# A change to a kernel

A Trainium2 kernel in Tile. Each change is traced through the code before it is run; then its result is given, and at the end why.

## The inputs

From the reference program:

~~~python
D_MODEL = 1024
BATCH = 1
SEQ = 512
DEPTH = 1
CHUNK = 64
N_HEADS = 16
N_KV_HEADS = 4
HEAD_DIM = 64
WINDOW = 128
WINDOW_CHUNKS = WINDOW // CHUNK
N_BUCKETS = 32
MAX_DISTANCE = 128
LRU_WIDTH = D_MODEL
LRU_BLOCKS = 16
LRU_BLOCK = LRU_WIDTH // LRU_BLOCKS
CONV_WIDTH = 4
LRU_C = 8.0
D_FF = 2816
RMS_EPS = 1e-6
Q_W = N_HEADS * HEAD_DIM
KV_W = N_KV_HEADS * HEAD_DIM
IN_W = Q_W + 2 * KV_W + 2 * LRU_WIDTH
N_BRANCHES = 2
NEG_INF = -1e30
kernel_name = "hybrid_rglru_swa_sink_macaron"
_drawn_inputs = setup_inputs
def setup_inputs(seed: int = 0) -> dict:
    key = jax.random.key(seed)
    ks = jax.random.split(key, 32)
    f32 = jnp.float32
    L, D = DEPTH, D_MODEL
    def nrm(k, shape, scale):
        return jax.random.normal(k, shape, f32) * scale
    def gain(k):
        return 1.0 + 0.05 * jax.random.normal(k, (L, D), f32)
    a0 = jax.random.uniform(ks[10], (L, LRU_WIDTH), f32, 0.9, 0.999)
    return {
        "x": jax.random.normal(ks[0], (BATCH, SEQ, D), f32),
        "ffn1_pre_g": gain(ks[1]),
        "ffn1_w1": nrm(ks[2], (L, D, D_FF), D ** -0.5),
        "ffn1_w3": nrm(ks[3], (L, D, D_FF), D ** -0.5),
        "ffn1_w2": nrm(ks[4], (L, D_FF, D), D_FF ** -0.5),
        "ffn1_post_g": gain(ks[5]),
        "mix_pre_g": gain(ks[6]),
        "w_in": nrm(ks[7], (L, D, IN_W), D ** -0.5),
        "conv_w": nrm(ks[8], (L, CONV_WIDTH, LRU_WIDTH), CONV_WIDTH ** -0.5),
        "conv_b": nrm(ks[9], (L, LRU_WIDTH), 0.02),
        "rg_a_w": nrm(ks[11], (L, LRU_BLOCKS, LRU_BLOCK, LRU_BLOCK), LRU_BLOCK ** -0.5),
        "rg_a_b": nrm(ks[12], (L, LRU_WIDTH), 0.1),
        "rg_x_w": nrm(ks[13], (L, LRU_BLOCKS, LRU_BLOCK, LRU_BLOCK), LRU_BLOCK ** -0.5),
        "rg_x_b": nrm(ks[14], (L, LRU_WIDTH), 0.1),
        "lru_lambda": jnp.log(a0) - jnp.log1p(-a0),
        "w_lru_out": nrm(ks[15], (L, LRU_WIDTH, D), LRU_WIDTH ** -0.5),
        "attn_sinks": nrm(ks[16], (L, N_HEADS), 0.5),
        "rel_bias": nrm(ks[17], (N_BUCKETS, N_HEADS), 0.5),
        "w_attn_out": nrm(ks[18], (L, Q_W, D), Q_W ** -0.5),
        "w_gate": nrm(ks[19], (L, D, N_BRANCHES * D), D ** -0.5),
        "b_gate": nrm(ks[20], (L, N_BRANCHES * D), 0.1),
        "w_o": nrm(ks[21], (L, D, D), D ** -0.5),
        "mix_post_g": gain(ks[22]),
        "ffn2_pre_g": gain(ks[23]),
        "ffn2_w1": nrm(ks[24], (L, D, D_FF), D ** -0.5),
        "ffn2_w3": nrm(ks[25], (L, D, D_FF), D ** -0.5),
        "ffn2_w2": nrm(ks[26], (L, D_FF, D), D_FF ** -0.5),
        "ffn2_post_g": gain(ks[27]),
    }
def setup_inputs(seed=0):
    import zlib
    import numpy as np
    out = dict(_drawn_inputs(seed))
    spreads = {}
    factors = {'rg_a_b': 3.773, 'attn_sinks': 8.0, 'ffn2_post_g': 3.935}
    for name, (base, spread) in spreads.items():
        noise = np.random.default_rng([zlib.crc32(name.encode()), seed]).standard_normal(out[name].shape)
        drawn = base * np.exp(spread * noise) if base else spread * noise
        out[name] = __import__('jax').numpy.asarray(drawn.astype(out[name].dtype))
    for name, factor in factors.items():
        out[name] = (out[name] * factor).astype(out[name].dtype)
    return out
~~~

## The kernel

This version passes the check below. Parts that the changes do not touch are left out, as marked.

~~~python
from contextlib import ExitStack
import numpy as np
import concourse.bass as bass
import concourse.tile as tile
from concourse import mybir
from concourse._compat import with_exitstack
from concourse.masks import make_identity
F32 = mybir.dt.float32
F32R = mybir.dt.float32r
AF = mybir.ActivationFunctionType
ALU = mybir.AluOpType
P = 128
SEQ = 512
D = 1024
KT = D // P
D_FF = 2816
FT = D_FF // P
NT = SEQ // P
N_HEADS = 16
# ... lines 20 to 22 left out
EPS = 1e-6
# ... lines 24 to 40 left out
def hybrid_layer(ctx: ExitStack, tc: tile.TileContext, a: dict, out: bass.AP):
    nc = tc.nc
    act, dve, pool, pe, sp = nc.scalar, nc.vector, nc.gpsimd, nc.tensor, nc.sync
    cp = ctx.enter_context(tc.tile_pool(name="cp", bufs=1))
    sm = ctx.enter_context(tc.tile_pool(name="sm", bufs=4))
    sb = ctx.enter_context(tc.tile_pool(name="sb", bufs=NSLOT))
    pp = ctx.enter_context(tc.tile_pool(name="pp", bufs=8, space=bass.MemoryType.PSUM))
    uid = [0]
    def slot(shape, dt=F32, name="s"):
        uid[0] += 1
        return sb.tile(shape, dt, tag="slot", name=f"{name}_{uid[0]}")
    def bank(name="ps"):
        uid[0] += 1
        return pp.tile([P, 512], F32, tag="ps", name=f"{name}_{uid[0]}")
    def small(w, name="m", bufs=4):
        uid[0] += 1
        return sm.tile([P, w], F32, tag=f"sm{w}", name=f"{name}_{uid[0]}", bufs={1: 11, 4: 12}.get(w, bufs))
    def f32(ap):
        return ap.bitcast(F32)
    ident = cp.tile([P, P], F32, name="ident")
    vec = cp.tile([P, V_N], F32, name="vec")
# ... lines 62 to 65 left out
    veps = cp.tile([P, NT], F32, name="veps")
# ... lines 67 to 70 left out
    h_scr = tc.dram_tile([NT, P, D], F32, name="h_scr")
    def h_load(src):
        for t in range(NT):
            h[t] = slot([P, D], name="h")
            sp.dma_start(out=h[t], in_=src[t])
    order = []
    def want(name, tiles):
        order.extend((name, i) for i in tiles)
    paired = set()
    def want_ffn(na, nb, n):
        for i in range(n):
            order.extend([(na, i), (nb, i)])
        for i in range(n, FT, 2):
# ... lines 84 to 86 left out
    want("w2a", TAIL_A)
    order += [("xr", i) for i in range(8)]
    order += [("wg", i) for i in range(8)]
    order += [("wk", 0), ("wk", 1), ("wv", 0), ("wv", 1)]
    order += [("wq", 0), ("wq", 1)]
    paired.update(range(len(order), len(order) + 8))
    order += [("xg", i) for i in range(8)]
    att_units = [("wq", 2), ("lru", 0), ("wq", 3), ("lru", 1), ("wq", 4), ("wq", 5), ("lru", 2), ("lru", 3)]
    att_units += [("wq", 6), ("lru", 4), ("wq", 7), ("lru", 5), ("lru", 6), ("lru", 7)]
    att_units += [("wg", i) for i in range(8, WGP)]
    order += att_units
# ... lines 98 to 104 stand in the diff
    raws, pairs = {}, {}
    loaded = set()
    def dma_one(k):
        if k not in loaded:
            nm, i = order[k]
            if order[k] in BY_CAST:
                raws[k] = slot([P, D], F32R, name="whi")
                pool.dma_start(out=raws[k], in_=a[nm][i * P : (i + 1) * P, :])
            else:
                raws[k] = slot([P, D], name=f"raw_{nm}{i}")
                sp.dma_start(out=raws[k], in_=a[nm][i * P : (i + 1) * P, :])
            loaded.add(k)
    def dma_to(n):
        while st["dma"] < min(n, len(order)):
            dma_one(st["dma"])
            st["dma"] += 1
    def split_dma(r, src, shape=(P, D), hi=None):
        lo = slot(list(shape), F32R, name="wlo")
        if hi is None:
            hi = slot(list(shape), F32R, name="whi")
            act.activation(hi, r, AF.Copy)
        act.activation(lo, r, AF.Copy, scale=-1.0)
        pool.dma_start(out=lo, in_=src, accum_op=ALU.add)
        return hi, lo
    def cast_split(k):
        assert k == st["split"]
        dma_to(k + 1)
        pairs[k] = hi, lo = raws.pop(k), slot([P, D], F32R, name="wlo")
        act.activation(lo, f32(hi), AF.Copy, scale=-1.0)
        nm, i = order[k]
        pool.dma_start(out=lo, in_=a[nm][i * P : (i + 1) * P, :], accum_op=ALU.add)
        st["split"] += 1
    def split_to(n):
        while st["split"] < min(n, len(order)) and st["split"] not in paired:
            k = st["split"]
            dma_to(k + 1)
            r = raws.pop(k)
            if order[k] in BY_DMA:
                nm, i = order[k]
                pairs[k] = split_dma(r, a[nm][i * P : (i + 1) * P, :])
            else:
                hi = slot([P, D], F32R, name="whi")
                lo = slot([P, D], F32R, name="wlo")
                if order[k] in BY_POOL:
                    pool.tensor_copy(hi, r)
                else:
                    act.activation(hi, r, AF.Copy)
                dve.tensor_tensor(out=lo, in0=r, in1=f32(hi), op=ALU.subtract)
                pairs[k] = (hi, lo)
            st["split"] += 1
    def get(nm, i, ahead=2, rawahead=3):
        k = st["get"]
        assert order[k] == (nm, i), (order[k], nm, i)
        dma_to(k + 1 + ahead)
        split_to(k + 1 + ahead)
        dma_to(st["split"] + rawahead)
        st["get"] += 1
        return pairs.pop(k)
    due = []
    now = [0]
    def later(n, fn, rank=1):
        uid[0] += 1
        due.append((now[0] + n, rank, uid[0], fn))
    def point(flush=False):
        now[0] += 1
        while True:
            first = min((d[0] for d in due), default=None)
# ... lines 172 to 176 left out
    def split2(hi, lo, src):
        act.activation(hi, src, AF.Copy)
        dve.tensor_tensor(out=lo, in0=src, in1=f32(hi), op=ALU.subtract)
    def mm_feat(ps, w, c0=0, c1=SEQ, xh=None, xl=None, ks=range(KT)):
# ... lines 181 to 192 left out
        ps = bank("f")
        mm_feat(ps, w, **kw)
        return ps
    def mm_tok(acc, x, t, w, first, last, ns=(0, 1), skip=False):
        wh, wl = w
        c = slice(t * P, (t + 1) * P)
        for n in ns:
            s = slice(n * 512, (n + 1) * 512)
            pe.matmul(acc[n], x[:, 0, c], wh[:, s], start=first, stop=False, skip_group_check=skip)
            pe.matmul(acc[n], x[:, 0, c], wl[:, s], start=False, stop=False, skip_group_check=skip)
            pe.matmul(acc[n], x[:, 1, c], wh[:, s], start=False, stop=last, skip_group_check=skip)
    NEWT = -0.5 * D**0.5
    class Rstd2:
        def first(self, ss, eps=D * EPS):
            self.b, self.v, self.r, self.e, self.r2 = (small(1, x) for x in ("b", "v", "r", "e", "r2"))
            dve.tensor_scalar(out=self.b, in0=ss[:, 0:1], scalar1=eps, scalar2=None, op0=ALU.add)
        def root(self, ss):
            act.activation(self.r, ss[:, 1:2], AF.Abs_reciprocal_sqrt, bias=self.b)
# ... lines 211 to 215 left out
    def rstd4(s4):
        v, r, e, r2 = (small(NT, x) for x in ("v", "r", "e", "r2"))
        dve.tensor_scalar(out=v, in0=s4, scalar1=D * EPS, scalar2=None, op0=ALU.add)
        act.activation(r, v, AF.Abs_reciprocal_sqrt)
        dve.tensor_tensor(out=e, in0=r, in1=r, op=ALU.mult)
        dve.tensor_tensor(out=e, in0=e, in1=v, op=ALU.mult)
        dve.scalar_tensor_tensor(out=r2, in0=e, scalar=-3.0, in1=r, op0=ALU.add, op1=ALU.mult)
        dve.tensor_scalar(out=veps, in0=v, scalar1=EPS, scalar2=None, op0=ALU.mult)
        return r2
    def bcast(name):
        t = slot([P, D], name=f"bc_{name}")
# ... lines 227 to 236 stand in the diff
            c, x, o = cs[n], acc[n], part and part[n]
            if o is not None:
                if x is not None:
                    dve.tensor_tensor(out=o, in0=x, in1=o, op=ALU.add)
                x = o
            act.activation(junk[:, c], x, AF.Square, accum_out=ss[:, j : j + 1])
            dve.scalar_tensor_tensor(out=fg[:, c], in0=x, scalar=scale, in1=gpost[:, c], op0=ALU.mult, op1=ALU.mult)
            if j:
                rs.root(ss)
            else:
                rs.first(ss, eps)
# ... lines 248 to 250 left out
        if last:
            cs = [slice(0, 512), slice(512, 768), slice(768, D)]
        for n, c in enumerate(cs):
            dve.scalar_tensor_tensor(out=dst[:, c], in0=fg[:, c], scalar=r, in1=h[t][:, c], op0=ALU.mult, op1=ALU.add)
            if after:
# ... lines 256 to 262 stand in the diff
            act.activation(junk[:, c], h[t][:, c], AF.Square, accum_out=ss[:, n : n + 1])
            if n:
                rs.first(ss)
                dve.tensor_tensor(out=hg[:, c], in0=h[t][:, c], in1=gpre[:, c], op=ALU.mult)
        post_norm(acc, t, gpost, scale * NEWT, h[t], half, eps=eps, mid=mid, part=part, ns=ns)
        ht = h[t]
        if spill:
            sp.dma_start(out=h_scr[t], in_=h.pop(t))
# ... lines 271 to 273 left out
        act.activation(hg[:, 512:], hg[:, 512:], AF.Copy, scale=r)
        return hg
    def transpose_mm(hg):
        banks = []
        for half in range(2):
# ... lines 279 to 282 left out
            banks.append(ps)
        return banks
    def transpose_out(banks, t, xf=None, parts=(0, 1)):
        c = slice(t * P, (t + 1) * P)
        for half, ps in enumerate(banks):
            ks = slice(half * 4, half * 4 + 4)
            v = ps.rearrange("p (k c) -> p k c", k=4)
            if 0 in parts:
                act.activation(uT[:, 0, ks, c], v, AF.Copy)
            if 1 in parts:
                dve.tensor_tensor(out=uT[:, 1, ks, c], in0=v, in1=f32(uT[:, 0, ks, c]), op=ALU.subtract)
        if xf:
            transpose_xf(banks, t, xf)
    def transpose_xf(banks, t, xf, halves=(0, 1)):
        for half in halves:
# ... lines 298 to 304 stand in the diff
        def accs(t):
            if t not in acc:
                acc[t] = [bank("acc"), bank("acc")]
            return acc[t]
        x_to = x_to or (lambda k: None)
        if not pre:
            both = min(2, F)
            for k in range(both):
                x_to(k + 1)
                w[k] = get(nm, k, ahead=both - k + 1)
            for tt in ((0, 1), (2, 3)):
                for k in range(both):
                    for t in tt:
                        mm_tok(accs(t), xs[k], t, w[k], k == 0, False)
                        if t % 2:
                            point()
            for k in range(both, F):
                x_to(k + 2)
                w[k] = get(nm, k, ahead=2 + (R - 2) * (k + 1) // F)
                for t in range(NT):
                    mm_tok(accs(t), xs[k], t, w[k], k == 0, False)
                    if t % 2:
                        point()
# ... lines 328 to 334 stand in the diff
                pool.tensor_scalar(out=g[1], in0=g[1], scalar1=NEWT, scalar2=None, op0=ALU.mult)
        def tails():
            for i, k in enumerate(tail):
                x_to(F + i + 1)
                w[k] = get(nm, k, ahead=max(0, len(tail) - 1 - i), rawahead=0 if pre else 2)
        def classical(t, n_):
            for k in tail:
                new = k == tail[0] and (t > 1 and n_ == 1 if pre else k == 0)
                mm_tok(accs(t), xs[k], t, w[k], new, k == tail[-1], (n_,), bool(pre))
        def norm(t, mid=None):
# ... lines 345 to 355 stand in the diff
            for u in range(5 * G):
                pre.step(u)
            tails()
            for t in range(2):
                acc[t] = [pre.bank["bc"][t], pre.bank["bx"][t]]
                for n_ in range(2):
                    classical(t, n_)
            pre.prep(5 * G + LEAD + 2)
            x_split(0)
            norm(0, lambda: x_split(1))
            pre.cap = 7 * G - 2
            for u in range(5 * G, 6 * G):
                pre.step(u)
            pre.cap = 7 * G
            for t in range(2, 4):
                acc[t] = [pre.bank["bu"][t - 2], bank("acc")]
                classical(t, 1)
            pre.prep(7 * G)
            pre.hid.eo.clear()
            x_split(2)
            norm(1)
            for u in range(6 * G, 7 * G):
                pre.step(u, (0,))
# ... lines 379 to 385 stand in the diff
            x_split(3)
            norm(2, lambda: [transpose_xf(trs[0], 0, xf), transpose_xf(trs[1], 1, xf, (0,))])
            transpose_xf(trs[1], 1, xf, (1,))
            for u in range(6 * G + 2, 7 * G):
                pre.step(u, (1,))
            classical(3, 0)
            pre.bank.clear()
        else:
            tails()
            vectors()
            split_to(st["get"] + len(first))
            dma_to(st["split"] + 2)
            for t in range(NT):
                for n_ in range(2):
                    classical(t, n_)
                if t == NT - 1:
# ... lines 402 to 404 left out
                if t == NT - 2:
                    transpose_out(trs[t - 1], t - 1)
                norm(t)
                if t == 1:
                    transpose_out(trs[t - 1], t - 1, xf)
        t = NT - 1
# ... lines 411 to 474 left out
    class Hidden:
        def __init__(self, seq, gs):
            self.seq, self.f, self.t, self.done, self.eo = seq, {}, {}, 0, {}
            self.single = [len(pq) == 1 for pq in gs]
            self.where = {b + odd: (g, odd, j) for g, pq in enumerate(gs) for j, b in enumerate(pq) for odd in range(2)}
        def place(self, f, own=None):
            if f in self.seq:
                return own
            g, odd, j = self.where[f]
            if g not in self.eo:
                if self.single[g]:
                    t = slot([P, 2, SEQ], name="hEO")
                    self.eo[g] = [t[:, 0:1, :], t[:, 1:2, :]]
                else:
                    self.eo[g] = [slot([P, 2, SEQ], name="hEO") for _ in range(2)]
            return self.eo[g][odd][:, j, :]
        def to(self, n):
            while self.done < min(n, len(self.seq)) and self.seq[self.done] in self.f:
                k = self.seq[self.done]
                hT = slot([P, 2, SEQ], F32R, name="hT")
                split2(hT[:, 0, :], hT[:, 1, :], self.f.pop(k))
                self.t[k] = hT
                self.done += 1
        def __getitem__(self, k):
            return self.t[k]
    class Halves:
        OPERANDS = {"m1": ("b11", 0, 0), "m2": ("b21", 1, 0), "m5": ("b12", 0, 1), "m6": ("b22", 0, 0), "m7": ("b11", 0, 1),
                    "m3": ("b22", 1, 0), "m4": ("b21", 1, 1)}
# ... lines 503 to 514 stand in the diff
            src, pq = a[self.nm], self.gs[i]
            row = (pq[0] + int(b[1]) - 1) * P
            step = (pq[-1] - pq[0]) * P * D or P * D
            return bass.AP(tensor=src.tensor, offset=src.offset + row * D + 512 * (int(b[2]) - 1), ap=[[D, P], [step, len(pq)], [1, 512]])
        def room(self, b, i):
            if len(self.gs[i]) == 2:
                return slot([P, 2, 512], name=f"raw_{self.nm}")
            key, j = (self.ROOM[b][0], i), self.ROOM[b][1]
            if key not in self.shared:
                self.shared[key] = slot([P, 2, 512], name=f"raw_{self.nm}")
            return self.shared[key][:, j : j + 1, :]
        def load(self, n):
            while self.loaded < min(n, len(self.loads)):
                b, i = self.loads[self.loaded]
                self.raw[b, i] = self.room(b, i)
                sp.dma_start(out=self.raw[b, i], in_=self.src(b, i))
                self.loaded += 1
        def x(self, i, odd, half):
            return self.hid.eo[i][odd][:, :, half * 256 : half * 256 + 256]
        def S(self, o, p, q, i, op=ALU.subtract):
            dve.tensor_tensor(out=self.x(i, *o), in0=self.x(i, *p), in1=self.x(i, *q), op=op)
        def T(self, o, q, i, room=None):
# ... lines 537 to 565 stand in the diff
                del self.raw["b11", i]
            elif m == "m4":
                del self.raw["b21", i]
                self.shared.pop((0, i), None)
        def prep(self, n, load=True):
            G = self.G
            while self.ready < min(n, self.cap):
                u = self.ready
                self.ready += 1
                m, i = self.names[u // G], u % G
                J = len(self.gs[i])
# ... lines 577 to 593 stand in the diff
                    n = u - self.again_at
                    self.again[n] = slot([P, 2, 512], name=f"raw_{self.nm}")[:, : len(self.gs[n]), :]
                    sp.dma_start(out=self.again[n], in_=self.src("b22", n))
                self.sums(m, i)
        def unit(self, u, ts=(0, 1)):
            m, i = self.names[u // self.G], u % self.G
# ... lines 600 to 603 left out
            hi, lo, xs = self.ops[u]
            if ts[-1] == 1:
                del self.ops[u]
            for j in range(len(self.gs[i])):
                for t in ts:
                    ps, c = self.bank[key][t], slice(t * P, (t + 1) * P)
                    pe.matmul(ps, xs[:, 0, j, c], hi[:, j, :], start=start and j == 0, stop=False, skip_group_check=True)
# ... lines 611 to 626 stand in the diff
        def step(self, u, ts=(0, 1)):
            self.prep(u + LEAD)
            for fn in self.hooks.get(u, ()):
# ... lines 630 to 636 stand in the diff
        hooks = {u: [] for u in range(7 * len(gs))}
        def tail_tile(n):
            hid.to(n + 1)
            split_to(st["get"] + n + 1)
        def h_back(t):
            h[t] = slot([P, D], name="h")
            sp.dma_start(out=h[t], in_=h_src(t))
        for at_, fn in zip(marks, (lambda n: dma_to(st["get"] + n + 1), tail_tile, h_back)):
            for n, u in enumerate(at_):
                hooks[u].append(lambda n=n, fn=fn: fn(n))
        half = Halves(nm, hid, hooks, gs, in_slots)
        pairs.more = lambda n: half.load(loads[n])
        ahead = lambda: half.prep(min(half.ready + 1, U_SLOTS))
        end = len(pairs.jobs) - 1
        late[end, 1], late[end, 2 if pairs.R is None else 3] = [ahead], [ahead]
        if pairs.R is None:
            late[end - 4, 1] = [lambda i=i: half.s1(i) for i in range(4)]
            late[end - 3, 1] = [lambda: half.load(3)]
            late[end - 2, 1] = [lambda i=i: half.t1(i) for i in range(2)]
            late[end - 1, 2] = [lambda: half.prep(1, False)]
            late[end, 1] = [lambda: half.t1(2)]
        else:
            late[5, 1].append(lambda: half.s1(0))
            late[9, 1].append(lambda: half.s1(1))
# ... lines 661 to 668 left out
    def last_gemm(nm, hid, half, gpost_name, scale):
        G, gpost = half.G, []
# ... lines 671 to 695 left out
    def mm_s(wa, x, ps, more=False, mark=True):
        wh, wl = wa
        for k in range(4):
            s = slice(k * P, (k + 1) * P)
            xh, xl = x(0, k), x(1, k)
            first = k == 0 and not more
# ... lines 702 to 706 left out
    class Pairs:
        def __init__(self, names, f0, f1, X, hid=None, R=None):
            self.R, self.more = R, None
            self.jobs = [(nm, f) for f in range(f0, f1, 2) for nm in names]
            self.na, self.X, self.hid = names[0], X, hid
            self.k0 = order.index((self.na, f0))
            self.w, self.c1, self.ready = {}, {}, set()
# ... lines 714 to 718 left out
        def prep(self, m, i, eng=None):
            if m >= len(self.jobs) or (m, i) in self.ready:
                return
            self.ready.add((m, i))
            k = self.k0 + 2 * m
            if i == 0:
                if k not in loaded or k + 1 not in loaded:
                    self.raws(m)
                s12, s34 = slot([P, 2 * QH], name="S12"), slot([P, 2 * QH], name="S34")
                self.w[m] = {"r": (raws.pop(k), raws.pop(k + 1)), "s": (s12, s34)}
            W = self.w[m]
            (ra, rb), (s12, s34) = W["r"], W["s"]
            a11, a12, a21, a22 = ra[:, :QH], ra[:, QH:], rb[:, :QH], rb[:, QH:]
            def both(src, w=2 * QH):
                hi = slot([P, w], F32R, name="whi")
                lo = slot([P, w], F32R, name="wlo")
                split2(hi, lo, src)
                return hi, lo
            def halves(p, a, b):
                W[a] = p[0][:, :QH], p[1][:, :QH]
                W[b] = p[0][:, QH:], p[1][:, QH:]
            def sums34(e):
                e.tensor_tensor(out=s34[:, QH:], in0=a12, in1=s12[:, QH:], op=ALU.subtract)
                e.tensor_tensor(out=s34[:, :QH], in0=a11, in1=a21, op=ALU.subtract)
            if i == 0:
                e = eng or pool
                e.tensor_tensor(out=s12[:, :QH], in0=a21, in1=a22, op=ALU.add)
                e.tensor_tensor(out=s12[:, QH:], in0=s12[:, :QH], in1=a11, op=ALU.subtract)
                if self.R is None:
                    sums34(e)
            elif i == 1:
                halves(both(ra), "a11", "a12")
            elif i == 2:
                if self.R is not None:
                    sums34(dve)
                halves(both(s12), "s1", "s2")
            elif i == 3:
                halves(both(s34), "s3", "s4")
            elif i == 4:
                t = slot([P, 2, QH], F32R, name="w22")
                split2(t[:, 0, :], t[:, 1, :], a22)
                W["a22"] = t[:, 0, :], t[:, 1, :]
            if all((m, x) in self.ready for x in range(5)):
                del W["r"], W["s"]
        def run(self, tail, hooks={}):
            X = self.X
# ... lines 765 to 767 left out
            for n, (nm, f) in enumerate(self.jobs):
                W = self.w.pop(n)
                first = nm == self.na
                tmp = slot([P, 4, 256], name="ct")
                q1, q5, u, v = (tmp[:, i, :] for i in range(4))
# ... lines 773 to 775 left out
                bu, bx, bc = (bank("c")[:, :256] for _ in range(3))
# ... lines 777 to 840 left out
    class GeluPairs(Pairs):
        def run(self, scans, yh, yl, tail, between):
# ... lines 843 to 848 left out
            for n, (nm, f) in enumerate(self.jobs):
                W = self.w.pop(n)
                tmp = slot([P, 4, 256], name="ct")
                q1, q5, u, v = (tmp[:, i, :] for i in range(4))
                c = slot([P, 2, SEQ], name="cc")
                bu, bx, bc = (bank("c")[:, :256] for _ in range(3))
# ... lines 855 to 892 left out
                def parts(c=c):
# ... lines 894 to 900 left out
    class GatePairs(Pairs):
        def run(self, gz, bias, tail):
# ... lines 903 to 906 left out
            for n, (nm, f) in enumerate(self.jobs):
                W = self.w[n]
                tmp = slot([P, 4, 256], name="ct")
                q1, q5, u, v = (tmp[:, i, :] for i in range(4))
                c = gz[f // 2] = slot([P, 2, SEQ], name="g")
                bu, bx, bc = (bank("c")[:, :256] for _ in range(3))
# ... lines 913 to 959 left out
    def load_w(u, kp):
        nm, i = order[u]
        c = slice(kp * 2 * P, (kp + 1) * 2 * P)
        sp.dma_start(out=raw3[u][:, c], in_=a[nm][i * P : (i + 1) * P, c])
# ... lines 964 to 969 left out
    tiny = small(4, "tiny")
# ... lines 971 to 974 left out
    sp.dma_start(out=vec, in_=a["vec"])
# ... lines 976 to 985 left out
    hid, X1 = Hidden(TAIL_A, GS_A), {}
# ... lines 987 to 995 left out
    ps = [bank("f") for _ in range(NS)]
    def split_first(u, kp):
        c = slice(kp * 2 * P, (kp + 1) * 2 * P)
        hi, lo = pair3[u]
# ... lines 1000 to 1011 left out
        for (hi, lo), p_ in zip(pair3, ps):
# ... lines 1013 to 1018 left out
    def scaled(k):
        for th in range(2):
            act.activation(xg[k // 4, th][:, k % 4, :], xts[k // 2][:, k % 2, th * 256 : th * 256 + 256], AF.Copy,
                           scale=vec[:, V_G1 + k : V_G1 + k + 1])
# ... lines 1023 to 1031 left out
    def squares():
        for t in range(NT):
            junk = slot([P, D], name="junk")
# ... lines 1035 to 1056 left out
    def bias_parts():
        t, u = oh
        n = NREL + 1
        hi, lo = u[:, n : n + N_HEADS], u[:, n + N_HEADS :]
# ... lines 1061 to 1063 left out
    def bias_rows():
        pse = bank("e")
        hi, lo, u = oh
# ... lines 1067 to 1128 left out
        hid.f[f] = silu_mul(t[:, 0, :], ps[2 * f + 1], t, hid.place(f, t[:, 1, :]))
# ... lines 1130 to 1142 left out
        hid.f[f] = t[:, 1, :]
    X1.update((b, uview(*q)) for b, q in (("b11", (0, 0)), ("b21", (1, 0)), ("b22", (1, 1))))
    P_ = pairs_a.prep
    for n, fn in (
        (1, lambda: t_sum(0)), (1, lambda: t_split(0)), (2, lambda: t_sum(1)),
        (3, lambda: P_(0, 0, dve)), (3, lambda: t_split(1)), (3, squares), (4, root),
        (5, lambda: P_(0, 1)), (5, lambda: t_sum(2)), (6, factor), (6, lambda: gate(0)), (7, lambda: swiglu(0)), (6, lambda: dma_to(pairs_a.k0 + 4)),
        (7, lambda: t_sum(3)), (7, lambda: t_split(2)), (8, lambda: P_(0, 2)), (7, lambda: gate(1)), (8, lambda: swiglu(1)),
        (9, lambda: P_(0, 3)), (9, lambda: P_(0, 4)), (10, lambda: t_split(3)), (10, lambda: P_(1, 0, dve)),
        *((2 * u - 3, lambda u=u: keep(u)) for u in range(2 * NG, 2 * NC1 - 1)),
    ):
        later(n, fn)
    for k in range(4):
        scaled(k)
    split_to(NS + 2)
    for k in range(4, KT):
        scaled(k)
    xts.clear()
    for u, ahead in zip(order[NS : 2 * NC1], [1] * (2 * NC1 - NS - 1) + [0]):
        single(*u, ahead)
    point(True)
    xg.clear()
    tg.clear()
# ... lines 1166 to 1170 left out
    late[7, 2], late[8, 2] = [lambda: softplus_terms((3, 1))], [softplus_out]
    h.clear()
    half = blocks("w2a", hid, pairs_a, late, lambda t: a["x"][t * P : (t + 1) * P, :], GS_A, MARKS_A, 6 * len(GS_A), LOAD_A)
    X1 = pairs_a = late = None
    for fn, at_ in zip((gate_kept, silu_kept, swiglu_kept), KEPT_AT):
        for f, u in zip(range(NG, NC1), at_):
# ... lines 1177 to 1183 stand in the diff
        r = slot([P, KT, P], name="rgraw")
        for nm, cs in (("rg_a_w", (0, 64)), ("rg_x_w", (64, 0))):
            v = a[nm].rearrange("(i two) p q -> two p i q", two=2)
            for par, c in enumerate(cs):
                pool.dma_start(out=r[64 * par : 64 * par + 64, :, c : c + 64], in_=v[par])
        hi = slot([P, KT, P], F32R, name="rghi")
        lo = slot([P, KT, P], F32R, name="rglo")
        act.activation(hi, r, AF.Copy)
        dve.tensor_tensor(out=lo, in0=r, in1=f32(hi), op=ALU.subtract)
        return hi, lo
    rgw = rg_load()
    def vcol(base, i):
        return vec[:, base + i : base + i + 1]
    def hcol(base, i):
        return bhalf[:, base - V_BA + i : base - V_BA + i + 1]
    def conv(ps, i):
        s0 = slot([P, 2, SEQ], name="xc_t")
        lru[i] = s0
        xc = s0[:, 0, :]
        act.activation(xc, ps, AF.Identity, scale=vcol(V_CW, 24 + i), bias=vcol(V_CB, i))
        for sh in (1, 2, 3):
            dve.scalar_tensor_tensor(
                out=xc[:, sh:], in0=ps[:, : SEQ - sh], scalar=vcol(V_CW, 8 * (3 - sh) + i),
                in1=xc[:, sh:], op0=ALU.mult, op1=ALU.add)
    def rg_gates(i):
# ... lines 1209 to 1211 left out
        xs = slot([P, 2, SEQ], F32R, name="xcs")
# ... lines 1213 to 1227 left out
        two = (rg_wait.pop(i - 1), me)
# ... lines 1229 to 1240 left out
        act.activation(e, t, AF.Exp, scale=cneg[:, i : i + 1], bias=cneg[:, i : i + 1])
        act.activation(t, t, AF.Tanh, scale=chalf[:, i : i + 1], bias=chalf[:, i : i + 1])
# ... lines 1243 to 1249 left out
        act.activation(t, t, AF.Sqrt, scale=0.25)
# ... lines 1251 to 1275 left out
        later(T_AT[0][n], lambda key=key, o_=o_: t_hi(key, xf[o_]), 3)
        later(T_AT[1][n], lambda key=key, o_=o_: t_lo(key, xf.pop(o_)), 3)
    for i, p in enumerate(PREP_AT):
        later(p, lambda i=i: pairs_g.prep(0, i), 3)
    later(PREP_1, lambda: pairs_g.prep(1, 0), 3)
    for n, p in enumerate(RAW_AT):
        later(p, lambda n=n: [dma_one(pairs_g.k0 + 2 * n + j) for j in range(2)], 3)
    lru, scans = {}, []
    for i, p in enumerate(CONV_AT):
        later(p, lambda i=i: conv(xr_ps[i], i))
    for i, p in enumerate(RG_AT):
        later(p, lambda i=i: rg_gates(i))
    for i in range(8):
        later(DECAY_AT[i], lambda i=i: rg_decay(i), 3)
        later(SCAN_AT[i], lambda i=i: rg_scan(i), 4)
# ... lines 1291 to 1293 left out
    gz = {}
# ... lines 1295 to 1299 left out
        ps = unit("wg", i)
        later(1, lambda i=i, ps=ps: gate_out(i, ps))
# ... lines 1302 to 1314 left out
        ps = unit("wk", i)
        later(1, lambda i=i, ps=ps: k_out(i, ps))
# ... lines 1317 to 1322 left out
        ps = bank("v")
# ... lines 1324 to 1331 left out
        later(1, lambda t=t, o=o: v_out(t, o))
# ... lines 1333 to 1343 left out
        ps = unit("wq", i)
        later(1, lambda i=i, ps=ps: q_out(i, ps))
# ... lines 1346 to 1353 left out
    BT, OH, OL, at = {}, {}, {}, {}
# ... lines 1355 to 1361 left out
    def att_s(g, j):
# ... lines 1363 to 1378 left out
        def scores():
            for x in range(4):
                dve.tensor_tensor_reduce(
                    out=pt[:, x, b0:256], in0=pss[x // 2][:, (x % 2) * 256 : (x % 2) * 256 + n], in1=BT[g][:, x, b0:256],
                    scale=1.0, scalar=sk[:, x : x + 1], op0=ALU.add, op1=ALU.max, accum_out=m[:, x : x + 1])
# ... lines 1384 to 1405 left out
        for ps, kt in zip(pss, kts):
# ... lines 1407 to 1413 left out
    def att_o(g, j, PH, PL, kts):
# ... lines 1415 to 1417 left out
        ps = bank("o")
# ... lines 1419 to 1424 left out
        def out():
            both = slot([P, 768], name="o")
            lo = both[0:64, :512]
# ... lines 1428 to 1449 left out
    X4 = {"b11": uview(0, 0), "b21": uview(1, 0), "b22": uview(1, 1)}
    pairs_m = GatePairs(("wg",), WGP, 16, X4)
    for i, p in GP_AT:
        later(p, lambda i=i: pairs_m.prep(0, i), 4)
    for n, p in enumerate(GRAW_AT):
        later(p, lambda n=n: dma_one(pairs_m.k0 + n), 3)
    for n, p in enumerate(TB_AT):
        later(p, lambda n=n: t_back(f"t{n + 1}"), 3)
    for n in range(len(steps)):
        later(1 + int(n * ATT_STEP) + (n >= 4), lambda n=n: emit_step(n))
    for nm, i in att_units:
        w = w_first or get(nm, i)
        w_first = None
        ps = bank("f")
        if nm == "lru":
            mm_feat(ps, w, xh=[yh[k // 2][:, k % 2, :] for k in range(KT)], xl=[yl[k // 2][:, k % 2, :] for k in range(KT)])
            later(1, lambda i=i, ps=ps: ya_out(i, ps))
            continue
        mm_feat(ps, w)
        if nm == "wq":
            later(1, lambda i=i, ps=ps: q_out(i, ps))
        else:
            later(1, lambda i=i, ps=ps: gate_out(i, ps))
    pairs_m.run(gz, lambda i: hcol(V_BG, i), lambda: split_to(st["split"] + 1))
    X4 = pairs_m = None
    w = get("wao", 0)
# ... lines 1476 to 1505 stand in the diff
        t = [slot([P, 4, 256], name="T") for _ in range(4)]
        tn.extend(t)
        dve.tensor_tensor(out=t[0], in0=xf[0, 1], in1=xf[0, 0], op=ALU.subtract)
        X2["t1"] = to_slots(t[0])
        dve.tensor_tensor(out=t[1], in0=xf[1, 1], in1=t[0], op=ALU.subtract)
# ... lines 1511 to 1519 stand in the diff
    X2["t3"] = to_slots(tn[2])
    hid.f[1] = silu_mul(bs[2], bs[3], out=hid.place(1))
    del bs
    late = {(0, 1): [lambda: X2.update(t4=to_uT(tn[3], 0, 1)), tn.clear]}
    pairs_b.prep(1, 1)
    half = blocks("w2b", hid, pairs_b, late, lambda t: h_scr[t], GS_B, MARKS_B, 7 * len(GS_B) - 4, LOAD_B)
    X2 = pairs_b = None
    last_gemm("w2b", hid, half, "ffn2_post_g", 0.5)
CONV_AT = (0, 1, 2, 4, 5, 6, 8, 10)
RG_AT = (3, 5, 7, 9, 11, 13, 15, 17)
WARM = 18
ATT_STEP = 2.2
ATT_LAG = (1, 1, 4, 1, 3, 1)
RG_LAG = 2
DECAY_AT = (9, 10, 13, 14, 17, 18, 21, 22)
# ... lines 1535 to 1541 stand in the diff
WGP = 14
GP_AT = ((0, 36), (1, 38), (2, 39), (3, 40), (4, 42))
# ... lines 1544 to 1550 stand in the diff
LEAD = 5
U_SLOTS = 4
LOAD_A, LOAD_B = (0, 3, 5, 5), (0, 4, 5, 6)
GS_A = (4, 6), (8, 10), (12, 14), (16, 18), (0, 20)
MARKS_A = (17, 18), (21, 22), (23, 26, 28, 29)
X_AT = (21, 22, 23, 24)
TAIL_B = ()
# ... lines 1558 to 1564 stand in the diff
def _cols(w):
    k, f = w.shape
    return np.ascontiguousarray(w.reshape(k // P, P, f // P, P).transpose(2, 1, 0, 3)).reshape(-1, k)
def _chan(v):
    return v.reshape(-1, P).T
def kernel(**inputs):
# ... lines 1571 to 1573 left out
    x = i["x"].reshape(SEQ, D)
    w_in = i["w_in"][0]
    wv = w_in[:, 1280:1536].reshape(2, 4, P, 256).transpose(0, 2, 1, 3).reshape(2 * P, D)
    vec = np.concatenate(
# ... lines 1578 to 1584 left out
    host = {
        "x": x, "xT": x.T, "vec": vec, "onehot": _onehot(), "rel_bias": i["rel_bias"],
        "w1a": _cols(i["ffn1_w1"][0]), "w3a": _cols(i["ffn1_w3"][0]), "w2a": i["ffn1_w2"][0],
        "wq": _cols(w_in[:, :1024]), "wk": _cols(w_in[:, 1024:1280]), "wv": wv,
        "xr": _cols(w_in[:, 1536:2560]), "xg": _cols(w_in[:, 2560:]),
# ... lines 1590 to 1608 left out
~~~

## The check

Each version is built for the chip and then run in the instruction-level simulator with its race detector on. The run must end, and the outputs must be finite and agree with the reference within bounds. A version can fail by a data race, a semaphore race, a deadlock, NaN or inf, wrong values, a read of memory that it has not written, or a refusal by the build. The simulator fills memory that was never written with NaN and refuses most reads of bytes that still belong to an earlier tile. Tile gives a tile its slot at its first write; tiles of one tag take their slots in the order in which the code first writes them, while other ready work may be reordered; a deadlock over slots is found when the kernel is built. The race detector takes semaphore waits and drains, with what follows from them, as order. Queue order serves between TensorE's matmuls and transposes, except in the row-tile case below; on another engine it does not order a compute instruction's write after an earlier compute instruction's read, whatever the distance. It also counts as data races, when nothing orders them, two engines on one PSUM bank and 32-partition quadrant, reads included; two matmuls from different row tiles of one tiling mode into one bank and quadrant; and two Pool instructions in which different Q7 cores both read or both write the same 16 partitions, the cores being counted from each operand's start partition. A wait on an engine's compute instruction covers its earlier compute instructions. Most reads of SBUF or PSUM bytes last written under another tensor's name are refused, padding included.

## Change 1, to the kernel above

~~~diff
--- before.py
+++ after.py
@@ -98,7 +98,7 @@
     paired.update(range(len(order), len(order) + 16 - WGP))
     order += [("wg", i) for i in range(WGP, 16)]
     order += [("wao", i) for i in range(8)]
-    want("wo", range(8))
+    want("wo", TAIL_W)
     want_ffn("w1b", "w3b", NC2)
     want("w2b", TAIL_B)
     st = {"dma": 0, "split": 0, "get": 0}
@@ -227,10 +227,13 @@
         src = a[name]
         pool.dma_start(out=t, in_=bass.AP(tensor=src.tensor, offset=src.offset, ap=[[0, P], [1, D]]))
         return t
+    rubbish = []
+    def waste():
+        return rubbish[0] if rubbish else slot([P, D], name="junk")
     def post_norm(acc, t, gpost, scale, dst, after=None, last=False, eps=D * EPS, mid=None, part=None, ns=(0, 1)):
         ss = small(2, "ss")
         fg = slot([P, D], name="fg")
-        junk = slot([P, D], name="junk")
+        junk = waste()
         cs = [slice(n * 512, (n + 1) * 512) for n in range(2)]
         rs = Rstd2()
         for j, n in enumerate(ns):
@@ -256,7 +259,7 @@
                 after(n, c)
     def norms(acc, t, gpost, scale, gpre, spill, eps, mid=None, part=None, ns=(0, 1)):
         hg = slot([P, D], name="hg")
-        junk = slot([P, D], name="junk")
+        junk = waste()
         ss = small(2, "ss")
         rs = Rstd2()
         def half(n, c):
@@ -298,7 +301,7 @@
             ps = banks[half]
             v = ps.rearrange("p (k c) -> p k c", k=4)
             act.activation(xf[half, t // 2][:, :, (t % 2) * P : (t % 2 + 1) * P], v, AF.Copy)
-    def tok_gemm(nm, xs, n, R, gpost_name, scale, gpre_name, first, x_to=None, xf=None, spill=False, then=None, eps=None, pre=None):
+    def tok_gemm(nm, xs, n, R, gpost_name, scale, gpre_name, first, x_to=None, xf=None, spill=False, then=None, eps=D * EPS, pre=None, at_=None):
         F = n - R
         acc = {}
         w = {}
@@ -328,7 +331,7 @@
         point(True)
         tail = list(pre.hid.seq) if pre else list(range(F, n))
         g, us, trs = [], {}, {}
-        ep = lambda t: D * EPS if eps is None else eps[:, t : t + 1]
+        ep = lambda t: eps if isinstance(eps, float) else eps[:, t : t + 1]
         def vectors():
             g.extend((bcast(gpost_name), bcast(gpre_name)))
             if not pre:
@@ -345,11 +348,12 @@
             us[t] = norms(acc[t], t, g[0], scale, g[1], spill, ep(t), mid, pre and pre.part(t), (1, 0) if pre and t > 1 else (0, 1))
         if pre:
             G = pre.G
-            pre.hooks[3 * G].append(vectors)
-            pre.hooks[4 * G + 2].append(lambda: act.activation(small(1, "tiny"), veps[:, 0:1], AF.Abs_reciprocal_sqrt))
-            pre.hooks[4 * G].append(lambda: act.activation(g[1], g[1], AF.Copy, scale=NEWT))
+            v_at, root_at, g_at, x_at = at_
+            pre.hooks[v_at].append(vectors)
+            pre.hooks[root_at].append(lambda: act.activation(small(1, "tiny"), vec[:, 0:1], AF.Abs_reciprocal_sqrt))
+            pre.hooks[g_at].append(lambda: act.activation(g[1], g[1], AF.Copy, scale=NEWT))
             x0 = st["get"] + len(tail)
-            for i, u in enumerate(X_AT):
+            for i, u in enumerate(x_at):
                 pre.hooks[u].append(lambda i=i: dma_to(x0 + i + 1))
             def x_split(i):
                 cast_split(x0 + i)
@@ -379,7 +383,7 @@
             trs[0] = transpose_mm(us[0])
             transpose_out(trs[0], 0)
             classical(2, 0)
-            for u in range(6 * G, 6 * G + 2):
+            for u in range(6 * G, min(6 * G + 2, 7 * G)):
                 pre.step(u, (1,))
             trs[1] = transpose_mm(us[1])
             transpose_out(trs[1], 1)
@@ -503,12 +507,14 @@
         BANK = {"m1": "bu", "m6": "bu", "m7": "bu", "m4": "bu", "m5": "bx", "m3": "bx", "m2": "bc"}
         names = ("m1", "m5", "m2", "m6", "m3", "m7", "m4")
         ROOM = {"b11": (0, 0), "b12": (0, 1), "t4": (0, 1), "b22": (1, 0), "b21": (1, 1)}
-        def __init__(self, nm, hid, hooks, gs, in_slots):
+        def __init__(self, nm, hid, hooks, gs, in_slots, fold=False):
+            self.fold = fold
             self.nm, self.hid, self.hooks, self.gs, self.in_slots = nm, hid, hooks, gs, in_slots
             self.G = G = len(gs)
             self.loads = [(b, i) for b in ("b11", "b21") for i in range(G)]
             self.cap = 7 * G
             self.again_at = self.names.index("m3") * G - 5
+            self.parts = {}
             self.raw, self.ops, self.loaded, self.ready = {}, {}, 0, 0
             self.bank, self.c, self.again, self.did, self.shared = {}, {}, {}, set(), {}
         def src(self, b, i):
@@ -537,29 +543,56 @@
             t = self.raw[o, i] = self.room(room or o, i)
             act.activation(t, self.raw[q, i], AF.Copy, scale=-1.0)
             pool.dma_start(out=t, in_=self.src(o, i), accum_op=ALU.add)
+        def once(self, what, i):
+            new = (what, i) not in self.did
+            self.did.add((what, i))
+            return new
         def t1(self, i):
-            if ("t", i) not in self.did:
-                self.did.add(("t", i))
+            if self.once("t1", i):
                 self.T("b12", "b11", i)
+        def t2(self, i):
+            if self.once("t2", i):
+                self.T("b22", "b12", i)
+        def t4(self, i):
+            if self.once("t4", i):
+                self.T("b21", "b22", i, "t4")
+        def w7(self, i):
+            if self.once("w7", i):
+                dve.tensor_tensor(out=self.raw["b11", i], in0=self.raw["b22", i], in1=self.raw["b11", i], op=ALU.subtract)
+        def fetch(self, u):
+            b, i = self.OPERANDS[self.names[u // self.G]][0], u % self.G
+            hi, lo = slot([P, 2, 512], F32R, name="whi"), slot([P, 2, 512], F32R, name="wlo")
+            pool.dma_start(out=hi, in_=self.src(b, i))
+            self.parts[u] = hi, lo
+        def rest(self, u):
+            b, i = self.OPERANDS[self.names[u // self.G]][0], u % self.G
+            hi, lo = self.parts[u]
+            act.activation(lo, f32(hi), AF.Copy, scale=-1.0)
+            pool.dma_start(out=lo, in_=self.src(b, i), accum_op=ALU.add)
+        def weight(self, u):
+            b, i = self.OPERANDS[self.names[u // self.G]][0], u % self.G
+            hi, lo = slot([P, 2, 512], F32R, name="whi"), slot([P, 2, 512], F32R, name="wlo")
+            split2(hi, lo, self.raw[b, i])
+            self.parts[u] = hi, lo
         def s1(self, i):
-            if ("s", i) not in self.did:
-                self.did.add(("s", i))
+            if self.once("s", i):
                 self.S((0, 1), (0, 1), (1, 1), i, ALU.add)
         def sums(self, m, i):
             if m == "m1":
                 self.t1(i)
                 self.s1(i)
             elif m == "m5":
-                self.T("b22", "b12", i)
+                self.t2(i)
                 del self.raw["b12", i]
                 self.S((0, 0), (0, 1), (0, 0), i)
             elif m == "m2":
-                dve.tensor_tensor(out=self.raw["b11", i], in0=self.raw["b22", i], in1=self.raw["b11", i], op=ALU.subtract)
+                self.w7(i)
                 self.S((1, 0), (1, 0), (0, 0), i)
-                del self.raw["b21", i]
+                if ("t4", i) not in self.did:
+                    self.raw.pop(("b21", i), None)
             elif m == "m6":
                 self.S((0, 1), (1, 1), (0, 0), i)
-                self.T("b21", "b22", i, "t4")
+                self.t4(i)
                 del self.raw["b22", i]
                 self.shared.pop((1, i), None)
             elif m == "m7":
@@ -577,17 +610,21 @@
                 if load:
                     self.load(max(G, u))
                 b, odd, half = self.OPERANDS[m]
-                hi = slot([P, 2, 512], F32R, name="whi")
-                if J == 2:
-                    lo = slot([P, 2, 512], F32R, name="wlo")
+                own = u not in self.parts
+                if not own:
+                    hi, lo = self.parts.pop(u)
                 else:
-                    hi, lo = hi[:, 0:1, :], hi[:, 1:2, :]
+                    hi = slot([P, 2, 512], F32R, name="whi")
+                    if J == 2:
+                        lo = slot([P, 2, 512], F32R, name="wlo")
+                    else:
+                        hi, lo = hi[:, 0:1, :], hi[:, 1:2, :]
                 if u < U_SLOTS or u >= self.in_slots:
                     xs = slot([P, 2, 2, 256], F32R, name="hx")
                 else:
                     xs = uT[:, :, (u + 1) % 8, :].rearrange("p e (j c) -> p e j c", j=2)
-                src = self.again.pop(i) if m == "m3" else self.raw[b, i]
-                split2(hi, lo, src)
+                if own:
+                    split2(hi, lo, self.again.pop(i) if m == "m3" else self.raw[b, i])
                 split2(xs[:, 0, :J, :], xs[:, 1, :J, :], self.x(i, odd, half))
                 self.ops[u] = hi, lo, xs
                 if self.again_at <= u < self.again_at + G:
@@ -611,16 +648,18 @@
                     pe.matmul(ps, xs[:, 0, j, c], lo[:, j, :], start=False, stop=False, skip_group_check=True)
                     pe.matmul(ps, xs[:, 1, j, c], hi[:, j, :], start=False, stop=i == self.G - 1, skip_group_check=True)
         def out(self, m, ts):
-            k, b = {"m1": ("q1", "bu"), "m5": ("q5", "bx"), "m6": ("u", "bu"), "m7": ("q5", "bu")}[m]
-            if m != "m7":
+            k, b = {"m1": ("q1", "bu"), "m5": ("q5", "bx"), "m6": ("u", "bu"), "m7": ("q5", "bu"), "m2": ("q1", "bc"), "m3": ("u", "bx")}[m]
+            if m in ("m1", "m5", "m6"):
                 self.c[k] = slot([P, 2, 512], name="hc")
             for t in ts:
                 o, ps = self.c[k][:, t, :], self.bank[b][t]
-                if m == "m7":
-                    dve.tensor_tensor(out=o, in0=ps, in1=o, op=ALU.add)
+                if m not in ("m1", "m5", "m6"):
+                    dve.tensor_tensor(out=o if m == "m7" else ps, in0=ps, in1=o, op=ALU.add)
                 else:
                     act.activation(o, ps, AF.Copy)
         def part(self, t):
+            if t < 2 and self.fold:
+                return None
             if t < 2:
                 return [self.c["q1"][:, t, :], self.c["u"][:, t, :]]
             return [None, self.c["q5"][:, t - 2, :]]
@@ -630,7 +669,7 @@
                 fn()
             self.unit(u, ts)
             m = self.names[u // self.G]
-            if u % self.G == self.G - 1 and m in ("m1", "m5", "m6", "m7"):
+            if u % self.G == self.G - 1 and m in ("m1", "m5", "m6", "m7") + (("m2", "m3") if self.fold else ()):
                 later(0, lambda: self.out(m, ts), 0)
             point()
     def blocks(nm, hid, pairs, late, h_src, gs, marks, in_slots, loads):
@@ -1177,7 +1216,8 @@
             half.hooks[u].insert(0, lambda f=f, fn=fn: fn(f))
     xf = {(hh, th): slot([P, 4, 256], name="xf") for hh in range(2) for th in range(2)}
     bs = tok_gemm(
-        "w2a", hid, FT, len(TAIL_A), "ffn1_post_g", 0.5, "mix_pre_g", [("xr", i) for i in range(4)], xf=xf, spill=True, eps=veps, pre=half)
+        "w2a", hid, FT, len(TAIL_A), "ffn1_post_g", 0.5, "mix_pre_g", [("xr", i) for i in range(4)], xf=xf, spill=True, eps=veps, pre=half,
+        at_=(15, 22, 20, X_AT))
     half = None
     hid = None
     def rg_load():
@@ -1476,30 +1516,48 @@
     point(True)
     xh = [OH[k // 2][:, k % 2, :] for k in range(KT)]
     xl = [OL[k // 2][:, k % 2, :] for k in range(KT)]
-    mg = []
+    mixed = Hidden(TAIL_W, GS_W)
+    hooks_w = {u: [] for u in range(7)}
+    half_w = Halves("wo", mixed, hooks_w, GS_W, 0, True)
     def mg_out(i, ps):
         t = gz[4 + i // 2][:, i % 2, :]
         dve.scalar_tensor_tensor(out=t, in0=t, scalar=1.0, in1=ps, op0=ALU.add, op1=ALU.mult)
-        dve.tensor_tensor(out=t, in0=t, in1=gz[i // 2][:, i % 2, :], op=ALU.add)
-        m = slot([P, 2, SEQ], F32R, name="mg")
-        act.activation(m[:, 0, :], t, AF.Copy, scale=0.5)
-        dve.scalar_tensor_tensor(out=m[:, 1, :], in0=t, scalar=0.5, in1=f32(m[:, 0, :]), op0=ALU.mult, op1=ALU.subtract)
-        mg.append(m)
+        dve.tensor_tensor(out=mixed.place(i, t), in0=t, in1=gz[i // 2][:, i % 2, :], op=ALU.add)
+        if i in TAIL_W:
+            m = mixed.t[i] = slot([P, 2, SEQ], F32R, name="mg")
+            act.activation(m[:, 0, :], t, AF.Copy)
+            later(1, lambda: dve.tensor_tensor(out=m[:, 1, :], in0=t, in1=f32(m[:, 0, :]), op=ALU.subtract), 0)
     hid, tn = Hidden(TAIL_B, GS_B), []
     X2 = {"b11": uview(0, 0), "b21": uview(1, 0), "b22": uview(1, 1)}
     pairs_b = Pairs(("w1b", "w3b"), NC2, FT, X2, hid)
     dma_one(pairs_b.k0)
     dma_one(pairs_b.k0 + 1)
-    for i, at_ in enumerate((2, 5, 7, 9, 11)):
+    for i, at_ in enumerate(PB_AT):
         later(at_, lambda i=i: pairs_b.prep(0, i))
+    for i, u in PBW_AT:
+        hooks_w[u].append(lambda i=i: pairs_b.prep(0, i))
+    half_w.load(1)
+    half_w.loads.pop()
+    half_w.fetch(0)
+    for n, fn in zip(W_AT, (
+        lambda: half_w.t1(0), lambda: half_w.rest(0), lambda: half_w.fetch(2), lambda: half_w.t2(0), lambda: half_w.rest(2),
+        lambda: half_w.weight(1), lambda: half_w.w7(0), lambda: half_w.t4(0), lambda: half_w.prep(1, False), lambda: half_w.prep(2, False),
+        lambda: half_w.weight(3), lambda: half_w.prep(3, False), lambda: half_w.fetch(4), lambda: half_w.prep(4, False), lambda: half_w.rest(4),
+    )):
+        later(n, fn, 2)
     for i in range(8):
         if i:
-            w = get("wao", i)
+            w = get("wao", i, rawahead=3 if i < 5 else 1)
         ps = bank("f")
         mm_feat(ps, w, xh=xh, xl=xl)
         later(1, lambda i=i, ps=ps: mg_out(i, ps))
     del xh, xl, OH, OL, KS, QS, BT
-    h_load([h_scr[t] for t in range(NT)])
+    def h_back(t):
+        h[t] = slot([P, D], name="h")
+        sp.dma_start(out=h[t], in_=h_scr[t])
+    for at_, fn in zip(MARKS_W, (lambda n: split_to(st["get"] + n + 1), h_back)):
+        for n, u in enumerate(at_):
+            hooks_w[u].append(lambda n=n, fn=fn: fn(n))
     xf = {(hh, th): slot([P, 4, 256], name="xf") for hh in range(2) for th in range(2)}
     def operands():
         act.activation(small(4, "tiny")[:, 0:1], vec[:, 0:1], AF.Silu)
@@ -1511,9 +1569,13 @@
         X2["t2"] = to_slots(t[1])
         pool.tensor_tensor(out=t[2], in0=xf[1, 1], in1=xf[0, 1], op=ALU.subtract)
         pairs_b.prep(1, 0)
+    rubbish.append(slot([P, D], name="junk"))
     bs = tok_gemm(
-        "wo", mg, KT, RO, "mix_post_g", 1.0, "ffn2_pre_g",
-        [("w1b", 0), ("w3b", 0), ("w1b", 1), ("w3b", 1)], xf=xf, spill=True, then=operands)
+        "wo", mixed, KT, len(TAIL_W), "mix_post_g", 1.0, "ffn2_pre_g",
+        [("w1b", 0), ("w3b", 0), ("w1b", 1), ("w3b", 1)], xf=xf, spill=True, then=operands, eps=4.0 * D * EPS, pre=half_w,
+        at_=(0, 2, 4, XW_AT))
+    half_w = mixed = hooks_w = None
+    rubbish.clear()
     dve.tensor_tensor(out=tn[3], in0=xf[1, 0], in1=tn[1], op=ALU.subtract)
     xf.clear()
     hid.f[0] = silu_mul(bs[0], bs[1], out=hid.place(0))
@@ -1535,7 +1597,7 @@
 SCAN_AT = (23,) * 8
 SCAN_LAG = (1, 2, 3, 4, 5, 6, 7, 8)
 T_AT = (3, 4, 5, 6), (4, 5, 6, 7)
-RAW_AT = (18, 27)
+RAW_AT = (2, 2, 4, 5, 6, 7, 8, 9, 9, 10, 11, 11, 12, 13, 14)
 PREP_AT = (22, 27, 29, 31, 33)
 PREP_1 = 30
 NSLOT = 42
@@ -1544,7 +1606,7 @@
 GRAW_AT = (29, 30)
 TB_AT = (34, 35, 36, 37)
 BY_DMA = {("wg", i) for i in range(2)}
-BY_CAST = {("xr", i) for i in range(4)}
+BY_CAST = {("xr", i) for i in range(4)} | {(nm, i) for nm in ("w1b", "w3b") for i in range(2)}
 BY_POOL = {("wg", i) for i in range(2, 8)} | {("wk", 0), ("wk", 1)}
 TAIL_A = (2, 3)
 KEPT_AT = (15, 16), (18, 19), (19, 20)
@@ -1558,7 +1620,13 @@
 GS_B = (0, 2), (4, 6), (8, 10), (12, 14), (16, 18), (20,)
 MARKS_B = (), (), (24, 26, 32, 34)
 GPOST_AT = 26
-RO = 6
+TAIL_W = (4, 5, 6, 7)
+GS_W = ((0, 2),)
+PB_AT = (1, 3, 5)
+PBW_AT = ((3, 2), (4, 3))
+W_AT = (2, 2, 4, 5, 6, 7, 9, 10, 10, 11, 12, 12, 13)
+MARKS_W = (0, 0, 1, 2), (1, 2, 3, 4)
+XW_AT = (1, 2, 3, 4)
 NC1 = 4
 NG = 2
 NC2 = 2
~~~

### Trace

1. The diff, hunk by hunk.
   - `want("wo", TAIL_W)`: the load order now holds four `wo` tiles, (4, 5, 6, 7), in place of eight.
   - `rubbish`/`waste`: the `junk` tile of `post_norm` and `norms` may be one shared slot.
   - `tok_gemm`: `eps` defaults to a float; `at_` carries the hook positions; the tiny root reads `vec`, not `veps`; a `min` bounds one step loop.
   - `Halves`: `fold`, `parts`, `once`, `t2`, `t4`, `w7`, `fetch`, `rest`, `weight`; `prep` takes operands from `parts`; `out` folds m2 and m3 into PSUM banks `bc` and `bx`.
   - The w2a call passes `at_=(15, 22, 20, X_AT)`.
   - The `wo` product becomes `half_w` with `GS_W = ((0, 2),)`, so G = 1 and there are seven units. A `zip(W_AT, (...))` schedules its preparation.
   - Constants: `RAW_AT` goes from 2 entries to 15. `BY_CAST` gains w1b and w3b 0 and 1. `RO` goes. `TAIL_W`, `GS_W`, `PB_AT`, `PBW_AT`, `W_AT`, `MARKS_W` and `XW_AT` come in.

2. Positions for w2a. `GS_A` has five groups, so G = 5. The old positions 3G, 4G + 2 and 4G are 15, 22 and 20. The tuple unpacks as `v_at, root_at, g_at, x_at`, which gives the same numbers. `vec[:, 0:1]` was written by the `vec` DMA at the start. `range(6 * G, min(6 * G + 2, 7 * G))` is 30..31 for G = 5, as before. This closes.

3. Is the folding in `out` legal? For m2, `k, b` is `("q1", "bc")`, and `dve.tensor_tensor(out=ps, in0=ps, in1=o, op=ALU.add)` has one PSUM input and one SBUF input, with an fp32 PSUM output. The Trainium skill's PSUM page allows at most one PSUM tensor input and asks for a 4-byte dtype on the write; both hold. Later matmuls of `classical` write without start where `new` is false, in those banks for t < 2. By the same page, VectorE writes leave the written-bits alone, and the bits there were set by m2's matmuls, so the addition stands. This closes.

4. Count the functions zipped with `W_AT`. The tuple of lambdas is: t1(0), rest(0), fetch(2), t2(0), rest(2), weight(1), w7(0), t4(0), prep(1), prep(2), weight(3), prep(3), fetch(4), prep(4), rest(4). That is fifteen. `W_AT = (2, 2, 4, 5, 6, 7, 9, 10, 10, 11, 12, 12, 13)` has thirteen entries. `zip` stops at the shorter, so `prep(4, False)` and `rest(4)` are never queued.

5. What follows from the missing pair? `fetch(4)` allocates hi and lo, and only hi is written, by `pool.dma_start(out=hi, in_=self.src(b, i))`. Then `step(0)` calls `self.prep(u + LEAD)`, and LEAD is 5, so unit 4 is prepared there: `hi, lo = self.parts.pop(u)`, with `own` false, so no `split2(hi, lo, ...)` runs. At unit 4 `pe.matmul(ps, xs[:, 0, j, c], lo[:, j, :], ...)` reads `lo`. `rest` is the only writer of that `lo`, and no printed line calls `rest(4)` outside the zip. This is a read of a tile never written, if the kernel gets that far. It is a real fault and is weighed in step 11.

6. The other constant with fifteen entries is `RAW_AT = (2, 2, 4, 5, 6, 7, 8, 9, 9, 10, 11, 11, 12, 13, 14)`. Its user is unchanged: `for n, p in enumerate(RAW_AT): later(p, lambda n=n: [dma_one(pairs_g.k0 + 2 * n + j) for j in range(2)], 3)`. Formerly n was 0 and 1, which brought in two jobs' raws, four tiles, at points 18 and 27.
   - n = 0, point 2: k0 and k0 + 1, the tiles xg 0 and 1.
   - n = 3, point 5: k0 + 6 and k0 + 7, xg 6 and 7, the last of the `xg` tiles.
   - n = 4, point 6: k0 + 8 and k0 + 9, which are `("wq", 2)` and `("lru", 0)`.
   - n = 14, point 14: k0 + 28 and k0 + 29. `att_units` has 8 + 6 + (14 - 8) = 20 entries, so these are wg 14 and 15.
   None indexes past `order`, since `wao` and more follow. The contents stay right: `loaded` keeps `dma_to` from a second load, and `raws` is keyed by k. The question is space.

7. How many slots do those loads hold by point 14? Each is `slot([P, D])` under tag `"slot"`, and the pool has NSLOT = 42. Thirty raws are held. When is the first freed? `pairs_g.prep(0, i)` is queued at 22 and later (`PREP_AT`); the attention units, whose splits pop the rest, come after the xg pairs in `order`. So all thirty last beyond point 14.

8. What else is live then?
   - `conv` does `s0 = slot([P, 2, SEQ], name="xc_t"); lru[i] = s0`, at `CONV_AT`, the last at 10. The scans are queued at 23, so eight `lru` tiles are live: 38 in total.
   - `rgw` keeps hi and lo for the gates, the last of which is at `RG_AT` 17: two more, 40 in total.
   - `get` with `ahead=2` keeps the two following pairs split: `whi` and `wlo` each, four slots: 44.
   - `dma_to(st["split"] + rawahead)` keeps raws ahead of those as well, and gates already computed lie in `gz`, whose body for single units is left out.
   The total exceeds 42 without the unseen tiles.

9. Can anything release in time? Tiles of one tag are first written in code order, so a raw load that finds no slot holds back every later first write under that tag. Freeing an `lru` tile needs the scan, freeing `rgw` needs `rg_gates(7)`, which first allocates `xcs` by `slot([P, 2, SEQ], F32R, name="xcs")`, and freeing a raw needs its split tiles, `whi` and `wlo`. All these allocations stand behind the blocked one. The pair splits of the next units also wait for new slots behind it. Even if the thirtieth raw just fitted by a more favourable count of the left-out lines, the next `xcs`, `whi` or `wlo` would ask for a slot while 38 raws and `lru` tiles stay. Does the unprinted unit loop possibly advance points differently? Between different points the order of the queued work depends only on points, and CONV at 10 and RAW at 14 precede RG at 15 and 17 and PREP at 22 in any case. The cycle stands.

10. Remaining places. `RO` is removed; its one printed use, in the `wo` call, is replaced by `len(TAIL_W)`. `GS_W` has one pair (0, 2), which with its odd partners covers 0..3, and the tail covers 4..7. `mixed.place(i, t)` returns `t` for tail tiles and an `hEO` half for the others, and the following `later` closes over `m` and `t` local to the call. `eps=4.0 * D * EPS` matches the dropped factor 0.5. No further fault follows.

11. Weighing. Two faults come from the constants: the fifteen-entry tuple at `RAW_AT`, and the thirteen entries at `W_AT`, which leave `lo` of unit 4 unwritten. The second could show only when the `wo` units are scheduled or run. The first stops slot allocation in the earlier mixer phase, and such a deadlock is found when the kernel is built. The forecast is a deadlock over slots, with the unwritten read as the alternative.

Verdict before the run: it deadlocks (chance of passing: 2 in 100).

### Result

The version deadlocked.

~~~text
DeadlockException: Deadlock detected!
Tile whi_783_4445 (needed by I-4447, InstTensorCopy from kernel.py::149) is waiting for a slot of tag 'slot' of pool 'sb' (bufs=42); all of that tag's slots are held by Xh_727_4218, Xh_730_4240, Xh_741_4277, Xh_746_4303, ig_725_4214, raw_lru0_748_4307, raw_lru1_763_4354, raw_lru2_773_4409, raw_lru3_774_4411, raw_lru4_776_4415, raw_lru5_780_4438, raw_wg3_735_4251, raw_wg4_751_4314, raw_wg5_769_4391, raw_wq2_747_4305, raw_wq3_762_4352, raw_wq4_765_4383, raw_wq5_766_4385, raw_wq6_775_4413, raw_wq7_779_4436, raw_xg0_717_4187, raw_xg1_718_4189, raw_xg2_719_4191, raw_xg3_720_4193, raw_xg4_731_4242,  [cut]
If the tiles on a line above must be live at the same time, raise bufs= for their tag or give some of them another tag.
  line 1672, in kernel: with tile.TileContext(nc) as tc:
~~~

## Trying a fix

Steps 6 and 9 found it: `whi_783` waits among the 42 slots while `raw_xg0` to `raw_xg4`, `raw_wq2` to `raw_wq7` and `raw_lru0` to `raw_lru5` hold theirs; the list is cut. `RAW_AT` needs its two late points. Steps 4 and 5 require fifteen in `W_AT`.

~~~diff
--- before.py
+++ after.py
@@ -1598,5 +1598,5 @@
 SCAN_LAG = (1, 2, 3, 4, 5, 6, 7, 8)
 T_AT = (3, 4, 5, 6), (4, 5, 6, 7)
-RAW_AT = (2, 2, 4, 5, 6, 7, 8, 9, 9, 10, 11, 11, 12, 13, 14)
+RAW_AT = (18, 27)
 PREP_AT = (22, 27, 29, 31, 33)
 PREP_1 = 30
@@ -1625,5 +1625,5 @@
 PB_AT = (1, 3, 5)
 PBW_AT = ((3, 2), (4, 3))
-W_AT = (2, 2, 4, 5, 6, 7, 9, 10, 10, 11, 12, 12, 13)
+W_AT = (2, 2, 4, 5, 6, 7, 8, 9, 9, 10, 11, 11, 12, 13, 14)
 MARKS_W = (0, 0, 1, 2), (1, 2, 3, 4)
 XW_AT = (1, 2, 3, 4)
~~~

With `(18, 27)` the early mixer loads only four raws ahead, as in the passing kernel. The fifteen points moved to `W_AT` match the fifteen lambdas in order, so `prep(4, False)` and `rest(4)` are queued and unit 4 gets its `lo`. The new risk is slot space around the `wao` units, where some preparations now start a point earlier beside `pairs_b` and `gz`. That count rests on left-out lines, but the values fit the list, so a pass is likely. Chance of passing: 86 in 100.

The patched version passed the check.

The run confirms the two tuples together: the build no longer stops and the outputs agree, though the patched version was not run on a chip. No run tested the `W_AT` line alone. The patch cures the fault and gives up nothing of the change but the early xg and attention loads. The forecast's "loads only four raws ahead" holds for `RAW_AT` alone, since `get` also loads ahead.

## Why change 1 failed

Tile's slot order, given with the check, decides the case: tiles of one tag are first written in code order, so the splits that would release the early raws stand behind an allocation that finds no free slot. Before the change, `RAW_AT` queued its four raws at points 18 and 27, close to the first `PREP_AT` point. The list of fifteen was likely meant for `W_AT`, where it matches the fifteen functions.

On a chip. The build stops while the instructions are being ordered, so no program exists and nothing reaches a chip.

The trace in hindsight. Steps 6 and 9 decided it, and the cause is right.

The total of step 8, "38" raws and `lru` tiles and then 44 at point 14, was never reached, and nor were the "Thirty raws" of step 7. The allocation that found no slot is `whi_783`, a split tile, and not the raw load that step 9 takes first; step 9 names `whi` only as its other case. The last early loads among the printed holders are raw_wq7 and raw_lru5, both of n = 9 at point 10, and no raw_lru6 stands beside raw_lru5. So at most twenty of the thirty loads had been placed. The cycle closed around point 10, with the Xh and ig tiles and three waiting wg raws among the holders. Step 8 itself left the unseen tiles out.

Step 3 is false in "set by m2's matmuls": m2 writes only `bc`. `bx` is written by m5 and m3. Step 7 is false in that splits of the attention units pop all the rest: wg 14 and 15 are in `paired`, where `split_to` stops, and go to `pairs_m.prep`, which is queued later still.

Steps 4 and 5 recount correctly: thirteen entries against fifteen functions, with `rest(4)` dropped. No run shows that second fault. The patched version lacks it, since its `W_AT` has fifteen entries.

To carry over. When a schedule tuple that drives early loads grows, follow `enumerate` to the last tile it loads and compare each load point with the point of its first consumer and the slots of that tag. Also compare the length of every tuple zipped with a list of functions.
